# A change to a kernel

A Trainium2 kernel in Tile. Each change is traced through the code before it is run; then its result is given, and at the end why.

## The inputs

From the reference program:

~~~python
D_MODEL = 1024
BATCH = 1
SEQ = 512
DEPTH = 2
N_MIXERS = 2
D_PLE = 256
D_FF = 2816
RMS_EPS = 1e-6
SSD_EXPAND = 2
SSD_D_INNER = SSD_EXPAND * D_MODEL
SSD_HEAD_DIM = 64
SSD_HEADS = SSD_D_INNER // SSD_HEAD_DIM
SSD_GROUPS = 8
SSD_D_STATE = 128
SSD_CONV = 5
SSD_CHUNK = 128
SSD_BC = SSD_GROUPS * SSD_D_STATE
SSD_CONV_DIM = SSD_D_INNER + 4 * SSD_BC
SSD_IN_DIM = SSD_D_INNER + SSD_CONV_DIM + 2 * SSD_HEADS
GRID_W = 64
NA_HEAD_DIM = 64
NA_HEADS = D_MODEL // NA_HEAD_DIM
NA_WIN_ROWS = 8
NA_WIN_COLS = 16
NA_QBLOCK_COLS = 16
NA_KBLOCK_COLS = NA_QBLOCK_COLS + NA_WIN_COLS
NA_RPB_ROWS = 2 * NA_WIN_ROWS - 1
NA_RPB_COLS = 2 * NA_WIN_COLS - 1
N_SSD_LAYERS = (DEPTH + 1) // 2
N_NA_LAYERS = DEPTH // 2
kernel_name = "bidir_hybrid_ssd_natten_macaron"
~~~

The reference program's inputs, by name, type and shape:

~~~text
x: float32 [1, 512, 1024]
p: float32 [2, 1, 512, 256]
ffn1_norm: float32 [2, 1024]
ffn1_w_gu: float32 [2, 1024, 5632]
ffn1_w_down: float32 [2, 2816, 1024]
mix_norm: float32 [2, 1024]
ffn2_norm: float32 [2, 1024]
ffn2_w_gu: float32 [2, 1024, 5632]
ffn2_w_down: float32 [2, 2816, 1024]
ple_norm: float32 [2, 1024]
ple_w_gate: float32 [2, 1024, 1024]
ple_w_proj: float32 [2, 256, 1024]
ple_post_norm: float32 [2, 1024]
ssd_w_in: float32 [1, 1024, 8256]
ssd_conv_w: float32 [1, 5, 6144]
ssd_conv_b: float32 [1, 6144]
ssd_dt_bias: float32 [1, 2, 32]
ssd_a_log: float32 [1, 2, 32]
ssd_d: float32 [1, 32]
ssd_norm: float32 [1, 2048]
ssd_w_out: float32 [1, 2048, 1024]
na_w_qkv: float32 [1, 1024, 3072]
na_q_norm: float32 [1, 64]
na_k_norm: float32 [1, 64]
na_rpb: float32 [1, 16, 15, 31]
na_w_out: float32 [1, 1024, 1024]
~~~

## The kernel

This version passes the check below. Parts that the changes do not touch are left out, as marked.

~~~python
from contextlib import ExitStack
import concourse.bass as bass
import concourse.tile as tile
from concourse import mybir
from concourse._compat import with_exitstack
F32 = mybir.dt.float32
F32R = mybir.dt.float32r
I32 = mybir.dt.int32
AF = mybir.ActivationFunctionType
ALU = mybir.AluOpType
AX = mybir.AxisListType
P = 128
T = 512
D = 1024
KD = D // P
DEPTH = 2
FF = 2816
NF = FF // P
FIRST = ((0, 6), (6, 10), (10, 14), (14, 18), (18, 22))
OTHERS = ((0, 4), (4, 8), (8, 12), (12, 16), (16, 22))
HT = T // 2
EPS = 1e-6
NH = 32
NG = 8
NC = T // P
NEG = -1.0e30
SCRATCH = 1024
FILL = 12288 - 10016
C_G1, C_GM, C_G2, C_GP, C_GQ = 0, 16, 32, 48, 64
C_SN = 80
C_D = 96
C_CW = 112
C_CB = 352
C_DTB, C_NQ, C_NK = 400, 401, 402
C_N = 403
M_LE, M_GE, M_GT, M_LT, M_ID, M_BLK, M_SEL = 0, 128, 256, 384, 512, 640, 768
M_N = 896
KC0 = (0, 8, 24, 32)
VAR = (0, 1, 1, 2)
TURN = (0, 3, 1, 4, 5, 2, 6)
def ffn_order(chunks):
# ... lines 42 to 45 left out
    for c in range(1, len(chunks)):
        a, b = chunks[c]
        blocks = [(p, i) for p in range(a // 2, b // 2) for i in TURN]
        begun = d = 4 if c == 1 else 0
        for n, (p, i) in enumerate(blocks):
            yield "block", p, i
            while d < KD and (d - begun + 1) * len(blocks) <= (KD - begun) * (n + 1):
# ... lines 53 to 58 left out
def trunk(ctx, tc, A, out):
    nc = tc.nc
    v, s, g, te, sy = nc.vector, nc.scalar, nc.gpsimd, nc.tensor, nc.sync
    cp = ctx.enter_context(tc.tile_pool(name="cp", bufs=1))
    sp = ctx.enter_context(tc.tile_pool(name="sp", bufs=12))
    fp = ctx.enter_context(tc.tile_pool(name="fp", bufs=1))
    v.memset(fp.tile([P, FILL // 4], F32, name="fill")[:, :1], 0.0)
    wp = ctx.enter_context(tc.tile_pool(name="wp", bufs=4))
    bp = ctx.enter_context(tc.tile_pool(name="bp", bufs=1))
    ps = ctx.enter_context(tc.tile_pool(name="ps", bufs=2, space=bass.MemoryType.PSUM))
    dp = ctx.enter_context(tc.tile_pool(name="dp", bufs=1, space=bass.MemoryType.DRAM))
    uid = [0]
    def nm(t):
        uid[0] += 1
        return f"{t}{uid[0]}"
    def sm(shape, dt=F32):
        return sp.tile([P] + list(shape), dt, name=nm("sm"), tag="sm", bufs=12)
    def slot(tag, bufs):
        return lambda dt=F32: bp.tile([P, T], dt, name=nm(tag), tag=tag, bufs=bufs)
    hs, t2, sc, sq = slot("hs", 8), slot("t2", 7), slot("sc", 15), slot("sq", 4)
    def md(dt=F32):
        return bp.tile([P, 2, T], dt, name=nm("md"), tag="md", bufs=24)
    def xa(dt=F32R):
        return md(dt)
    def rt(dt=F32):
        return bp.tile([P, T], dt, name=nm("rt"), tag="rt", bufs=3)
    def bank(tag, bufs):
        return ps.tile([P, T], F32, name=nm("ps"), tag=tag, bufs=bufs)
    mm_bank = lambda: bank("mm", 5)
    px_bank = lambda: bank("px", 3)
    cst = cp.tile([P, C_N], F32, name="cst")
    h = [hs() for _ in range(KD)]
    msk = cp.tile([P, M_N], F32, name="msk")
    ones_d = cp.tile([P, P], F32, name="ones_d")
    v.memset(ones_d, 1.0 / D)
    mean = {}
    for scale in (1.0, 4.0, 0.5):
        mean[scale] = cp.tile([P, P], F32R, name=f"mean{len(mean)}")
        s.mul(out=mean[scale], in_=ones_d, mul=scale)
    idle = ps.tile([P, T], F32, name="idle", tag="px", bufs=3)
    for _ in range(14):
        te.matmul(out=idle[:, :P], lhsT=ones_d, rhs=ones_d, start=True, stop=True)
    warm = cp.tile([P, 1], F32, name="warm")
    ident = msk[:, M_ID:M_ID + P]
    def col(i):
        return cst[:, i:i + 1]
    def park(k):
        hd = dp.tile([P, T], F32, name=nm("hd"))
        sy.dma_start(out=hd, in_=h[k])
        h[k] = None
        return hd
    def fetch(k, hd):
        h[k] = hs()
        sy.dma_start(out=h[k], in_=hd)
    stop = A.get("stage", 4 * DEPTH)
    def plan():
        for i in range(stop):
            l, w = divmod(i, 4)
            if w in (0, 2):
                gu, gw, dn = [A[f"w_{x}{2 * l + w // 2}"] for x in ("gu", "gw", "dn")]
                chunks = FIRST if i == 0 else OTHERS
                plain = chunks[0][1]
                def ahead(p, i_):
                    if i_ == 0:
                        yield "g", [gw[p - plain // 2, x, y] for x, y in ((1, 0), (0, 0), (1, 1), (0, 1))]
                    yield "s", (p, i_)
                for what, *a in ffn_order(chunks):
                    if what == "plain":
                        for x in range(2):
                            yield "u", gu[a[0], x]
                            if 2 * a[0] + x == (6 if i == 0 else 3):
                                for n in range(3):
                                    yield from ahead(plain // 2, n)
                    elif what == "block":
                        yield "o", a
                        if a[1] in TURN[4:] and a[0] < NF // 2 - 1:
                            yield from ahead(a[0] + 1, TURN.index(a[1]) - 4)
                    elif what in ("down", "pair"):
                        b = chunks[a[0]]
                        for d in range(a[1], a[1] + 1 + (what == "pair")):
                            yield "u", dn[d, :, b[0] * P:b[1] * P]
                    elif w == 2:
                        for n in range(2):
                            yield "u", A["w_proj"][l, n]
            elif w == 3:
                for n in range(KD):
                    yield "u", A["w_gate"][l, n]
            elif l % 2 == 0:
                for n in range(65):
                    yield "u", A["w_in"][n]
                for x in range(2):
                    for d in range(KD):
                        yield "u", A["w_out"][d, :, x * 1024:(x + 1) * 1024]
            else:
                for n in range(24):
                    yield "u", A["w_qkv"][n]
                for d in range(KD):
                    yield "u", A["w_ao"][d]
    todo = list(plan())
    loads = [x for what, a in todo if what in "gu"
             for x in (zip(a, ("wr", "wr", "md", "md")) if what == "g" else [(a, "wr")])]
    todo = iter(todo)
    raws, ready, splits, group, blocks = [], [], [], [], {}
    waiting = {"wr": 0, "md": 0}
    def load_unit():
        src, tag = loads.pop(0)
        raw = wp.tile([P, 1024], F32, name=nm("wr"), tag="wr", bufs=4) if tag == "wr" else wide()
        n = src.shape[-1]
        sy.dma_start(out=raw[:, :n], in_=src)
        raws.append((raw, n, tag))
        waiting[tag] += 1
    def take():
        if not raws:
            load_unit()
        raw, n, tag = raws.pop(0)
        waiting[tag] -= 1
        return raw, n
    def top_up():
        while loads and waiting[loads[0][1]] < {"wr": 3, "md": 2}[loads[0][1]]:
            load_unit()
    def split_raw(raw, n):
        hi = wp.tile([P, 1024], F32R, name=nm("wh"), tag="wh", bufs=3)
        splits.append(s.copy(out=hi[:, :n], in_=raw[:, :n]))
        lo = wp.tile([P, 1024], F32R, name=nm("wl"), tag="wl", bufs=3)
        split_raw.low = v.tensor_sub(out=lo[:, :n], in0=raw[:, :n], in1=hi[:, :n])
        ready.append((hi, lo))
    def wide():
        return md().rearrange("p a b -> p (a b)")
    def prep_next():
        item = next(todo, None)
        if item is None:
            return False
        what, a = item
        if what == "u":
            split_raw(*take())
        elif what == "g":
            group[:] = [take()[0] for _ in range(4)]
        elif what == "s":
            p, i = a
            a21, a11, a22, a12 = group
            with tc.issue_after(split_raw.low.ins):
                if i == 0:
                    blocks[p] = {0: a11, 2: a21, 3: wide(), 4: a12, 6: a22}
                    v.tensor_add(out=blocks[p][3], in0=a21, in1=a22)
                elif i == 1:
                    blocks[p][1] = blocks[p][5] = wide()
                    v.tensor_sub(out=blocks[p][1], in0=blocks[p][3], in1=a11)
                else:
                    v.tensor_sub(out=a21, in0=a11, in1=a21)
        else:
            p, i = a
            if i == 5:
                form_fifth(p)
            split_raw(blocks[p][i], 1024)
            if i == 1:
                unformed.add(p)
        top_up()
        return True
    unformed = set()
    def form_fifth(p):
        if p in unformed:
            unformed.discard(p)
            b = blocks[p]
            v.tensor_sub(out=b[5], in0=b[4], in1=b[5])
    def unit(last=False):
        while (not last or not ready) and len(ready) < 3 and prep_next():
            pass
        return ready.pop(0)
    def ahead(norm):
        with tc.issue_after(norm.ss.last.ins):
            for _ in range(4):
                prep_next()
    def part(xp, x, cols):
        return xp[x][:, cols] if isinstance(xp, tuple) else xp[:, x, cols]
    def gemm(pt, w, pairs, first=True, last=True, off=0, cols=slice(0, T), behind=False):
        hi, lo = w
        n = len(pairs)
        for k, xp in enumerate(pairs):
            sl = slice((off + k) * P, (off + k + 1) * P)
            m = te.matmul(out=pt, lhsT=hi[:, sl], rhs=part(xp, 0, cols), start=first and k == 0, stop=False)
            if behind and k == 0:
                tc.keep_in_program_order(m)
            te.matmul(out=pt, lhsT=hi[:, sl], rhs=part(xp, 1, cols), start=False, stop=False)
            gemm.last = te.matmul(out=pt, lhsT=lo[:, sl], rhs=part(xp, 0, cols), start=False,
                                  stop=last and k == n - 1)
    def side_by_side(pts, pairs, mid=None, at=4, then=None):
        ws = [unit() for _ in pts]
        k = len(pairs) - 1
        for pt, w in zip(pts, ws):
            c = min(at, k) if mid and pt is pts[-1] else k
            gemm(pt, w, pairs[:c], last=False)
            if mid and pt is pts[-1] and at <= k:
                mid()
            if then and c < k:
                gemm(pt, w, pairs[c:c + 1], first=False, last=False, off=c)
                then()
                c += 1
            if c < k:
                gemm(pt, w, pairs[c:k], first=False, last=False, off=c)
        for pt, w in zip(pts, ws):
            gemm(pt, w, pairs[k:], first=False, off=k)
        if mid and at > k:
            mid()
    def split(dst, src, gain):
        if gain is None:
            cast = s.copy(out=dst[:, 0, :], in_=src)
            split.low = v.tensor_sub(out=dst[:, 1, :], in0=src, in1=dst[:, 0, :])
        else:
            cast = s.activation(out=dst[:, 0, :], in_=src, func=AF.Copy, scale=gain)
            split.low = v.scalar_tensor_tensor(out=dst[:, 1, :], in0=src, scalar=gain, in1=dst[:, 0, :],
                                               op0=ALU.mult, op1=ALU.subtract)
        return cast
    def newton_rsqrt(m, y, a):
        v.tensor_scalar(out=y.bitcast(I32), in0=m.bitcast(I32), scalar1=1, scalar2=None, op0=ALU.arith_shift_right)
        v.tensor_scalar(out=y.bitcast(I32), in0=y.bitcast(I32), scalar1=-1, scalar2=0x5F3759DF,
                        op0=ALU.mult, op1=ALU.add)
        for _ in range(3):
            v.tensor_mul(out=a, in0=y, in1=y)
            v.scalar_tensor_tensor(out=a, in0=a, scalar=-0.5, in1=m, op0=ALU.mult, op1=ALU.mult)
            last = v.scalar_tensor_tensor(out=y, in0=a, scalar=1.5, in1=y, op0=ALU.add, op1=ALU.mult)
        return last
    def seeded_rsqrt(m, y, a):
        s.activation(out=y, in_=m, func=AF.Ln)
        s.activation(out=y, in_=y, func=AF.Exp, scale=-0.5)
        s.activation(out=a, in_=y, func=AF.Square)
        v.scalar_tensor_tensor(out=a, in0=a, scalar=-0.5, in1=m, op0=ALU.mult, op1=ALU.mult)
        v.scalar_tensor_tensor(out=y, in0=a, scalar=1.5, in1=y, op0=ALU.add, op1=ALU.mult)
    class SumSq:
        def __init__(self):
            self.acc = None
        def add(self, src, fast=False):
            q = sq()
            s.activation(out=q, in_=src, func=AF.Square)
            if self.acc is None:
                self.acc = q
            else:
                (v if fast else g).tensor_add(out=self.acc, in0=self.acc, in1=q)
        def begin(self, scale=1.0, eps=EPS, behind=None):
            self.scale, self.hi, self.lo = scale, sq(F32R), rt(F32R)
            cast = s.copy(out=self.hi, in_=self.acc)
            with tc.issue_after((behind or cast).ins):
                s.preload_act_table_set("natural_log_exp_and_others")
            self.last = v.scalar_tensor_tensor(out=self.lo, in0=self.acc, scalar=eps * D / (scale * P), in1=self.hi,
                                               op0=ALU.add, op1=ALU.subtract)
        def spread(self, follows=None):
            pt = px_bank()
            for k, x in enumerate((self.hi, self.lo)):
                te.matmul(out=pt, lhsT=mean[self.scale], rhs=x, start=k == 0, stop=k == 1)
            y, a = rt(), self.acc
            s.activation(out=y, in_=pt, func=AF.Ln)
            s.activation(out=y, in_=y, func=AF.Exp, scale=-0.5)
            square = s.activation(out=a, in_=y, func=AF.Square)
            if follows is not None:
                with tc.issue_after(square.ins):
                    s.preload_act_table(follows)
            v.scalar_tensor_tensor(out=a, in0=a, scalar=-0.5, in1=pt, op0=ALU.mult, op1=ALU.mult)
            v.scalar_tensor_tensor(out=y, in0=a, scalar=1.5, in1=y, op0=ALU.add, op1=ALU.mult)
            self.y = y
        def end(self):
            return self.y
    class Norm:
        def __init__(self, gain, alloc=xa):
            self.gain = gain
            self.alloc = alloc
            self.ss = SumSq()
            self.pairs = []
        def prep(self, k, count=True):
            pr = self.alloc()
            self.last_cast = split(pr, h[k], col(self.gain + k))
            self.pairs.append(pr)
            if count:
                self.count(k)
        def count(self, k, fast=False):
            self.ss.add(h[k], fast=fast or k == KD - 1)
        def begin(self, half=False):
            if half:
                self.ss.begin(4.0, 4.0 * EPS)
            else:
                self.ss.begin()
        def spread(self, follows):
            self.ss.spread(follows)
        def end(self):
            return self.ss.end()
    def ffn(norm, nxt, between=None, first=None, at=4):
        R = [None]
        mids = {}
        held = []
        def mid():
            norm.begin()
            ahead(norm)
# ... lines 349 to 382 left out
        def activate(f, pg, pu):
            gm = t2()
            v.tensor_mul(out=gm, in0=pg, in1=R[0])
            s.activation(out=gm, in_=gm, func=AF.Silu)
            um = t2()
            v.tensor_mul(out=um, in0=pu, in1=R[0])
            v.tensor_mul(out=um, in0=um, in1=gm)
            m = md(F32R)
            split(m, um, None)
            mids[f] = m
        xs = [[None] * 4 for _ in range(7)]
        spare = []
        def sc_r():
            return bp.tile([P, T], F32R, name=nm("sc"), tag="sc", bufs=15)
# ... lines 397 to 419 left out
            def room():
                if kk < 3:
                    return sc_r(), sc_r()
                m = md(F32R)
                return m[:, 0, :], m[:, 1, :]
# ... lines 425 to 432 left out
        def block(p, i):
# ... lines 434 to 458 left out
            def whole(to, more=False):
                half = [to[:, j * HT:(j + 1) * HT] for j in range(2)]
                for j, o in enumerate(half):
                    if more:
                        first = v.tensor_add(out=o, in0=pt[j][:, HT:], in1=o)
                    else:
                        first = s.copy(out=o, in_=pt[j][:, HT:])
                for j, o in enumerate(half):
                    with tc.issue_after(first.ins):
                        whole.last = v.tensor_add(out=o, in0=pt[j][:, :HT], in1=o)
            if i in (0, 1):
# ... lines 470 to 473 left out
                if i == 0:
                    with tc.issue_after(whole.last.ins):
                        form_fifth(p)
            elif i == 3:
                k["q"] = t2()
                s.copy(out=k["q"], in_=pt[0])
            elif i in (5, 4):
                to = "u" if i == 5 else "s"
                v.tensor_add(out=k[to], in0=pt[0], in1=k[to])
                s.activation(out=k[to], in_=k[to], func=AF.Silu)
            elif i == 2:
                whole(k["q"], True)
                v.tensor_mul(out=k["q"], in0=k["q"], in1=k["u"])
                k["hl"] = md(F32R), md(F32R)
                for j in range(2):
                    mids[2 * p + j] = tuple(y[:, j, :] for y in k["hl"])
                halve(k["hl"], k["q"], slice(HT, T))
            else:
                w = t2()
                whole(w)
                v.tensor_mul(out=k["s"], in0=w, in1=k["s"])
                halve(k["hl"], k["s"], slice(0, HT))
        def halve(hl, x, c):
            x = x.rearrange("p (j t) -> p j t", j=2)
            s.copy(out=hl[0][:, :, c], in_=x)
            v.tensor_sub(out=hl[1][:, :, c], in0=x, in1=hl[0][:, :, c])
        made, left, owed = None, [0, 1, 2, 3], []
        chunks = FIRST if first else OTHERS
        for what, *a in ffn_order(chunks):
            if what == "plain":
                if left and R[0] is not None:
                    sums(left.pop(0))
                gate_up(a[0])
            elif what == "block":
                if between and a in ([chunks[-1][0] // 2, 0], [NF // 2 - 1, 4]):
                    next(between)
# ... lines 510 to 513 left out
                owed = []
            elif what == "between":
                made = between and next(between)
            else:
                c, d = a
                last = c == len(chunks) - 1
                mine = [mids[f] for f in range(*chunks[c])]
                if what == "pair":
                    pts = [(mm_bank if d else px_bank)() for _ in range(2)]
                    side_by_side(pts, mine)
                    owed += [(d, pts[0]), (d + 1, pts[1])]
                    continue
                pt = mm_bank() if last else px_bank()
                gemm(pt, unit(last and d == KD - 1), mine)
                v.scalar_tensor_tensor(out=h[d], in0=pt, scalar=0.5, in1=h[d], op0=ALU.mult, op1=ALU.add)
                if last:
# ... lines 530 to 533 left out
    def ple_proj(l):
# ... lines 535 to 547 left out
        for n in range(KD):
            if n % 4 == 0:
                w = unit()
            pt = mm_bank()
            gemm(pt, w, prs, off=2 * (n % 4))
            if n % 2 == 0:
                cur = xa(F32)
            dst = cur[:, n % 2, :]
            s.copy(out=dst, in_=pt)
            ss.add(dst)
            pp.append(dst)
        def finish():
            r3 = ss.end()
            for n in range(KD):
                pp[n] = (pp[n], r3)
        yield pp, (lambda: ss.begin(4.0, 4.0 * EPS)), ss.spread, finish
    def ple(l, norm, pp, nxt):
        halves = (slice(0, T // 2), slice(T // 2, T))
        def gate(n, pt, R, cs):
            if isinstance(pp[n], tuple):
                p_, r3 = pp[n]
                tc.keep_in_program_order(
                    v.scalar_tensor_tensor(out=p_, in0=p_, scalar=col(C_GQ + 8 * l + n), in1=r3, op0=ALU.mult,
                                           op1=ALU.mult))
                pp[n] = p_
            u = t2()[:, cs]
            v.tensor_mul(out=u, in0=pt, in1=R[:, cs])
            s.activation(out=u, in_=u, func=AF.Tanh)
            v.scalar_tensor_tensor(out=u, in0=u, scalar=1.0, in1=pp[n][:, cs], op0=ALU.add, op1=ALU.mult)
            v.tensor_add(out=h[n][:, cs], in0=h[n][:, cs], in1=u)
        R = None
        for n in range(KD):
            if n == KD - 1 and nxt is done:
                w = unit()
                for x, cs in enumerate(halves):
                    pt = mm_bank()
                    gemm(pt[:, cs], w, norm.pairs, cols=cs)
                    gate(n, pt[:, cs], R, cs)
                    (sy, s)[x].dma_start(out=out[:, n, cs], in_=h[n][:, cs])
                continue
            pt = mm_bank()
            w = unit(n == KD - 1)
            c = 1 if n == 1 else KD
            gemm(pt, w, norm.pairs[:c], last=c == KD, behind=n == 0)
            if n == 1:
                norm.spread(AF.Tanh)
                gemm(pt, w, norm.pairs[c:], first=False, off=c)
            if n == 0:
                norm.begin(half=True)
                held = pt
                continue
            if n == 1:
                R = norm.end()
                gate(0, held, R, slice(0, T))
                nxt(0)
            for cs in ((slice(0, T),) if n < KD - 1 else halves):
                gate(n, pt[:, cs], R, cs)
            nxt(n)
    def ssd(norm, nxt):
        ccw = cp.tile([P, 288], F32, name="ccw")
        v.tensor_scalar(out=ccw, in0=cst[:, C_CW:C_CW + 288], scalar1=0.5, scalar2=None, op0=ALU.mult)
        ea = cp.tile([P, 64], F32, name="ea")
        sy.dma_start(out=ea, in_=A["alog"].to_broadcast([P, 64]))
        ones_t = cp.tile([P, P], F32, name="ones_t")
        v.memset(ones_t, 1.0)
        hk = list(h)
        hd = [park(k) for k in range(KD)]
        ptd = mm_bank()
        gemm(ptd, unit(), norm.pairs)
        norm.begin()
        pt0, w0 = mm_bank(), unit()
        gemm(pt0, w0, norm.pairs[:1], last=False)
        norm.spread(None)
        tc.keep_in_program_order(s.activation(out=ea, in_=ea, func=AF.Exp))
        R = norm.end()
        gemm(pt0, w0, norm.pairs[1:], first=False, off=1)
        keep = md()
        dtk = keep[:, 0, :].rearrange("p (c k) -> p c k", c=NC)
        cum = keep[:, 1, :256].rearrange("p (d c h) -> p d c h", d=2, c=NC)
        dte = keep[:, 1, 256:].rearrange("p (d c h) -> p d c h", d=2, c=NC)
        cdec = cp.tile([P, 3, 2, 32], F32, name="cdec")
        crow = dp.tile([2, NH, T], F32, name="crow")
        vrow = dp.tile([2, NH, T], F32, name="vrow")
        zf = t2()
        v.tensor_mul(out=zf[:64], in0=ptd[:64], in1=R[:64])
        s.activation(out=zf[:64], in_=zf[:64], func=AF.Identity, bias=cst[:64, C_DTB:C_DTB + 1])
        xn = []
        for k in range(KD):
            t = t2()
            v.scalar_tensor_tensor(out=t, in0=hk[k], scalar=col(norm.gain + k), in1=R, op0=ALU.mult, op1=ALU.mult)
            xn.append(md(F32R))
            split(xn[k], t, None)
            if k == 5:
                prep_next()
        def steps():
            c4 = lambda ap: ap.rearrange("p (c k) -> p c k", c=NC)
            pt = px_bank()
            for c in range(NC):
                te.transpose(out=pt[:, c * 64:(c + 1) * 64], in_=zf[:64, c * P:(c + 1) * P], identity=ident[:64, :64])
            z, e, q, acc = [sc()[:, :256] for _ in range(4)]
            s.copy(out=z, in_=pt[:, :256])
            v.scalar_tensor_tensor(out=e, in0=z, scalar=-1.0, in1=z, op0=ALU.mult, op1=ALU.max)
            s.activation(out=e, in_=e, func=AF.Exp, scale=-1.0)
            v.tensor_scalar(out=q, in0=e, scalar1=2.0, scalar2=None, op0=ALU.add)
            v.reciprocal(out=q, in_=q)
            g.tensor_mul(out=e, in0=e, in1=q)
            g.tensor_mul(out=q, in0=e, in1=e)
            v.tensor_scalar(out=acc, in0=q, scalar1=1.0 / 15, scalar2=None, op0=ALU.mult)
            for i in (13, 11, 9, 7, 5, 3):
                v.scalar_tensor_tensor(out=acc, in0=acc, scalar=1.0 / i, in1=q, op0=ALU.add, op1=ALU.mult)
            v.scalar_tensor_tensor(out=acc, in0=acc, scalar=1.0, in1=e, op0=ALU.add, op1=ALU.mult)
            v.tensor_scalar(out=z, in0=z, scalar1=0.0, scalar2=None, op0=ALU.max)
            v.scalar_tensor_tensor(out=dtk[:, :, :64], in0=c4(acc), scalar=2.0, in1=c4(z), op0=ALU.mult, op1=ALU.add)
            v.tensor_scalar(out=dtk[:, :, 64:], in0=dtk[:, :, :64], scalar1=1.0e-37, scalar2=None, op0=ALU.max)
            steps.log = s.activation(out=dtk[:, :, 64:], in_=dtk[:, :, 64:], func=AF.Ln)
            da = c4(q)
            v.scalar_tensor_tensor(out=da, in0=dtk[:, :, :64], scalar=-1.0,
                                   in1=ea.unsqueeze(1).to_broadcast([P, NC, 64]), op0=ALU.mult, op1=ALU.mult)
            yield
            pc = px_bank()
            for i, (mk, o) in enumerate(((M_LE, 0), (M_GE, 32), (M_GT, 0), (M_LT, 32))):
                te.matmul(out=pc[:, i * P:(i + 1) * P], lhsT=msk[:, mk:mk + P], rhs=da[:, :, o:o + 32],
                          start=True, stop=True)
            s.copy(out=keep[:, 1, :256], in_=pc[:, :256])
            s.activation(out=keep[:, 1, 256:], in_=pc[:, 256:], func=AF.Exp)
            pz = px_bank()
            te.matmul(out=pz[:, :256], lhsT=ones_t, rhs=da, start=True, stop=True)
            for st in range(3):
                for dr in range(2):
                    c = st if dr == 0 else 3 - st
                    s.activation(out=cdec[:, st, dr, :], in_=pz[:, c * 64 + dr * 32:c * 64 + dr * 32 + 32], func=AF.Exp)
            v.tensor_mul(out=dte, in0=dte, in1=dtk[:, :, :64].rearrange("p c (d h) -> p d c h", d=2))
            pr = px_bank()
            rowt = sc()
            for dr in range(2):
                te.transpose(out=pr[:, dr * P:(dr + 1) * P], in_=keep[:, 1, dr * P:(dr + 1) * P], identity=ident)
            s.copy(out=rowt[:, :256], in_=pr[:, :256])
            s.activation(out=rowt[:, 256:], in_=pr[:, :256], func=AF.Exp)
            def lines(to, x):
                for c in range(NC):
                    sy.dma_start(out=to[:, :, cs(c)].rearrange("d h t -> h d t"),
                                 in_=rowt[c * 32:(c + 1) * 32, x:x + 256].rearrange("h (d t) -> h d t", d=2))
            lines(crow, 0)
            yield
            lines(vrow, 256)
            yield
        ydram = dp.tile([16, P, T], F32, name="ydram")
        ss = SumSq()
        def conv(src, ct, dst, after=None):
            a = t2()
            w = lambda j: ccw[:, j * 48 + ct:j * 48 + ct + 1]
            conv.tap = s.activation(out=a, in_=src, func=AF.Identity, scale=w(2), bias=ccw[:, 240 + ct:241 + ct])
            if after:
                with tc.issue_after(conv.tap.ins):
# ... lines 702 to 707 left out
            def close():
                th = t2()
                with tc.issue_after(steps.log.ins):
                    tanhs.append(s.activation(out=th, in_=a, func=AF.Tanh))
                v.scalar_tensor_tensor(out=dst, in0=th, scalar=1.0, in1=a, op0=ALU.add, op1=ALU.mult)
            return close
        tanhs = []
        def project(gi):
# ... lines 716 to 719 left out
            for i in range(8):
                raw = gi == 0 and i < 3
                if gi == 0 and i == 0:
                    pt = pt0
                else:
                    pt, w = mm_bank(), unit()
                    c = 6 if gi == 0 and i == 6 else KD
                    gemm(pt, w, (norm.pairs if raw else xn)[:c], last=c == KD)
                    if c < KD:
                        with tc.issue_after(gemm.last.ins):
                            next(sizes)
                        gemm(pt, w, xn[c:], first=False, off=c)
                if gi > 1 and i == 0:
                    yield
                if i < 6:
                    if raw:
                        xb = t2()
                        v.tensor_mul(out=xb, in0=pt, in1=R)
# ... lines 738 to 745 left out
                if i > 5:
                    th = t2()
                    s.activation(out=th, in_=pt, func=AF.Tanh, scale=0.5)
                    v.scalar_tensor_tensor(out=zt[:, i - 6, :], in0=th, scalar=1.0, in1=pt, op0=ALU.add, op1=ALU.mult)
                yield bt, ct_, xt, zt
        def bc4(ap):
            return ap.unsqueeze(2).to_broadcast([P, 4, 64])
        def f4(ap):
            return ap.rearrange("p (a b) -> p a b", a=4)
        cs = lambda c: slice(c * P, (c + 1) * P)
        def expo(gi, j):
            hd, dr = 4 * gi + j // 2, j % 2
            cb = hs()
            sy.dma_start(out=cb, in_=crow[dr, hd:hd + 1, :].to_broadcast([P, T]))
            e = sc()
            for c in range(NC):
                s.activation(out=e[:, cs(c)], in_=cb[:, cs(c)], func=AF.Relu, scale=-1.0,
                             bias=cum[:, dr, c, hd:hd + 1])
            for c in range(NC):
                s.activation(out=e[:, cs(c)], in_=e[:, cs(c)], func=AF.Exp, scale=-1.0,
                             bias=dtk[:, c, 64 + dr * 32 + hd:65 + dr * 32 + hd])
            return e
        def spaced(j):
            with tc.issue_after(conv.tap.ins):
                return expo(0, j)
        def scan(gi, bt, ct_, xt, zt, e0):
            h0 = 4 * gi
            es = list(e0)
            def need(n):
                while len(es) <= min(7, n + (gi == 0)):
                    es.append(spaced(len(es)) if gi == 0 else expo(gi, len(es)))
            def masked(j):
                g.tensor_mul(out=es[j], in0=es[j], in1=cbm[j % 2])
                if j % 2:
                    g.tensor_add(out=es[j - 1], in0=es[j - 1], in1=es[j])
            tok = []
            for c in range(NC):
                pt = px_bank() if c % 2 == 0 else mm_bank()
                srcs = [xt[:, 0], xt[:, 1]] + [bt[:, dr] for dr in range(2) if c != 3 - 3 * dr]
                w_ = P * len(srcs)
                for i, src in enumerate(srcs):
                    te.transpose(out=pt[:, cs(i)], in_=src[:, cs(c)], identity=ident)
                if c % 2 == 0:
                    tk = md()
                copied[:] = [s.copy(out=tk[:, c % 2, :w_], in_=pt[:, :w_])]
                tok.append(tk[:, c % 2, :])
            if gi == NG - 1:
# ... lines 793 to 849 left out
            def within(j):
                pd = px_bank()
                for c in range(NC):
                    for hh in range(2):
                        o = (2 * j + hh) * 64
                        te.matmul(out=pd[hh * 64:(hh + 1) * 64, cs(c)], lhsT=tok[c][:, o:o + 64],
                                  rhs=es[4 * j + 2 * hh][:, cs(c)], start=c == 0, stop=c == NC - 1)
                y = sc()
                v.scalar_tensor_tensor(out=y, in0=xt[:, j, :], scalar=col(C_D + 2 * gi + j), in1=pd,
                                       op0=ALU.mult, op1=ALU.add)
                return y
# ... lines 861 to 882 left out
                def finish():
                    v.tensor_mul(out=y, in0=y, in1=zt[:, j, :])
                    ss.add(y)
                    if gi == NG - 1:
                        late.append(y)
                    else:
                        sy.dma_start(out=ydram[2 * gi + j], in_=y)
# ... lines 890 to 920 left out
        def row(k, pr):
            if k in rows:
                return rows.pop(k)
            yt = pr[:, 1, :].bitcast(F32)
            sy.dma_start(out=yt, in_=ydram[k])
            return yt
        def early_rows():
            for k in range(6):
                rows[k] = t2()
                sy.dma_start(out=rows[k], in_=ydram[k])
            for k in (6, 7):
                held_[k] = md(F32R)
                rows[k] = row(k, held_[k])
        def later_rows():
            for k in range(8, 14):
                rows[k] = t2()
                sy.dma_start(out=rows[k], in_=ydram[k])
        held_, row_cast, casts = {}, [], {}
        copied = []
        def pairs_of(ks):
            res = []
            for k in ks:
                pr = held_.pop(k) if k in held_ else md(F32R)
                yt = row(k, pr) if k < 14 else late[k - 14]
                cast = casts[k] = split(pr, yt, col(C_SN + k))
                if k < 6:
                    row_cast[:] = [cast, split.low]
                res.append(pr)
            return res
# ... lines 950 to 974 left out
        def count(gi, i):
            if gi == NG - 1:
                return 1
            if gi:
                return int(0 < i < 7)
            return (0, 0, 1, 1, 1, 1, 2, 1)[i]
        before = None
# ... lines 982 to 1041 left out
    def attention(norm, nxt):
        hd = [park(k) for k in range(KD)]
        gqk = cp.tile([P, 1], F32, name="gqk")
        v.scalar_tensor_tensor(out=gqk, in0=col(C_NQ), scalar=0.125, in1=col(C_NK), op0=ALU.mult, op1=ALU.mult)
        kz, stacked = [], {}
        R = None
        sel_ = sc(F32R)
        sel = sel_[:, :P]
        s.copy(out=sel, in_=msk[:, M_SEL:M_SEL + P])
        def stack(src, a):
            kt = md(F32R)
            for x in range(2):
                sy.dma_start(out=kt[x * 64:(x + 1) * 64].bitcast(F32), in_=src[a * 64:(a + 1) * 64])
            return kt
        unlaid = []
        def lay(j, kn):
            if j < 2:
                stacked[j] = [stack(kn.bitcast(F32), a) for a in range(2)]
            else:
                kz[j] = dp.tile([P, 2, T], F32, name=nm("kd"))
                sy.dma_start(out=kz[j], in_=kn.bitcast(F32))
        def keys(js):
            nonlocal R
            raw, sq_, wait = [], [], []
            for j in js:
                if j == 7:
                    yield
                if j == 0:
                    pts = [mm_bank(), mm_bank()]
                    side_by_side(pts, norm.pairs, norm.begin, 7)
                    wait += enumerate(pts)
                if j < 2:
                    continue
                pt = mm_bank()
                if j == 2:
                    w = unit()
                    norm.spread(None)
                    R = norm.end()
# ... lines 1080 to 1107 left out
            rkd = dp.tile([8, T], F32, name=nm("rkd"))
# ... lines 1109 to 1130 left out
        row_factor = cp.tile([P, NC], F32, name="row_factor")
        def turn_factor():
            pr = px_bank()
            for c in range(NC):
                te.transpose(out=pr[:, c * 64:(c + 1) * 64], in_=R[:64, c * P:(c + 1) * P], identity=ident[:64, :64])
            s.copy(out=row_factor, in_=pr[:, :256].rearrange("p (c k) -> p c k", c=NC)[:, :, 0])
# ... lines 1137 to 1150 left out
        def half_gemm(pt, w, half):
            gemm(pt, w, norm.pairs[4 * half:4 * half + 4], first=half == 0, last=half == 1, off=4 * half,
                 behind=True)
        def project(j):
# ... lines 1155 to 1168 left out
            qs = [bp.tile([P, T], F32R, name=nm("hs"), tag="hs", bufs=8) for _ in range(2)]
# ... lines 1170 to 1172 left out
            for a in range(2):
                r_ = slice(a * 64, (a + 1) * 64)
                qt = bp.tile([P, T], F32R, name=nm("hs"), tag="hs", bufs=8)
# ... lines 1176 to 1207 left out
        def attend(j):
            bias, qk, rq = made.pop(j)
            st, pT = {}, {}
            def scores(bs):
                pscore = [px_bank() for _ in range(2)]
                for n, b in enumerate(bs):
                    for (qt, kt), p in zip(qk, pscore):
                        for y in range(2):
                            te.matmul(out=p[:, n * 256:(n + 1) * 256], lhsT=qt[:, b * P:(b + 1) * P],
                                      rhs=kt[:, y, KC0[b] * 8:KC0[b] * 8 + 256], start=y == 0 and n == 0,
                                      stop=y == 1 and n == 1)
                for n, b in enumerate(bs):
                    soften(b, [p[:, n * 256:(n + 1) * 256] for p in pscore])
# ... lines 1221 to 1240 left out
            def turn(b):
                pp = (px_bank, mm_bank)[b % 2]()
                x = st.pop(b)
                for i in range(4):
                    te.transpose(out=pp[:, i * P:(i + 1) * P], in_=x[:, i * P:(i + 1) * P], identity=ident)
                y = pT[b] = sc()
                s.copy(out=y, in_=pp)
            def weigh(po):
                vk = by_token[j // 2]
                for b in (3, 0, 2, 1):
                    y = pT.pop(b)
                    for u in range(2):
                        for a in range(2):
                            i = 2 * a + u
                            te.matmul(out=po[a * 64:(a + 1) * 64, b * P:(b + 1) * P],
                                      lhsT=vk[b][u][:, (j % 2) * P + a * 64:(j % 2) * P + (a + 1) * 64],
                                      rhs=y[:, i * P:(i + 1) * P], start=b == 3 and u == 0, stop=b == 1 and u == 1)
# ... lines 1258 to 1265 left out
            if j % 2 == 0:
                yield
            po = mm_bank()
            weigh(po)
            op = opr[j] = md(F32R)
# ... lines 1271 to 1273 left out
        def out_start():
            for d in range(4):
                pt, w = mm_bank(), unit()
                gemm(pt, w, opr[:3], last=False, behind=True)
                yield
                gemm(pt, w, opr[3:6], first=False, last=False, off=3, behind=True)
                outs.append((pt, w))
                yield
# ... lines 1282 to 1290 left out
        for j in range(9):
            beside = project(j) if j < 8 else out_start()
            for n, _ in enumerate(beside):
                due = (j, n) == (0, 1) or n in (1, 3) and 0 < j < 6 and (j, n) != (5, 3)
                if due and (j, n) != (1, 1):
# ... lines 1296 to 1305 left out
        for d in range(KD):
            if d < 4:
                pt, w = outs[d]
                gemm(pt, w, opr[6:], first=False, off=6)
            else:
                pt = mm_bank()
                gemm(pt, unit(d == KD - 1), opr)
            fetch(d, hd[d])
            v.tensor_add(out=h[d], in0=pt, in1=h[d])
            nxt(d)
    done = lambda d: sy.dma_start(out=out[:, d, :], in_=h[d])
    gains = [c + 8 * l for l in range(DEPTH) for c in (C_G1, C_GM, C_G2, C_GP)]
    n = Norm(C_G1)
    begun = [(loads.pop(0)[0], wp.tile([P, 1024], F32, name=nm("wr"), tag="wr", bufs=4)) +
             tuple(md(F32R).rearrange("p a b -> p (a b)") for _ in range(2)) for _ in range(4)]
    s.dma_start(out=cst[:, :C_GM], in_=A["cst"][:, :C_GM])
    s.activation(out=warm, in_=ones_d[:, 0:1], func=AF.Silu)
    for _ in begun:
        next(todo)
    def half(x):
        return slice(512 * x, 512 * x + 512)
    def bring(u, x):
        sy.dma_start(out=begun[u][1][:, half(x)], in_=begun[u][0][:, half(x)])
    def cut(u, x):
        src, raw, hi, lo = begun[u]
        cast = s.copy(out=hi[:, half(x)], in_=raw[:, half(x)])
        v.tensor_sub(out=lo[:, half(x)], in0=raw[:, half(x)], in1=hi[:, half(x)])
        return cast
    order = (0, (0, 0), (1, 0), 1, (2, 0), (3, 0), 2, 3, (0, 1), (1, 1), 4, 5, (2, 1), (3, 1), 6, 7)
    for o in order:
        if isinstance(o, int):
            sy.dma_start(out=h[o], in_=A["x"][:, o, :])
        else:
            bring(*o)
    top_up()
    sy.dma_start(out=cst[:, C_GM:], in_=A["cst"][:, C_GM:])
    sy.dma_start(out=msk, in_=A["msk"])
    for o in order:
        if isinstance(o, int):
            n.prep(o, False)
        else:
            last_cut = cut(*o)
    def first(pts, pairs):
        done_ = [0] * 4
        here, cut_ = 0, [0] * 4
        for o in order:
            if isinstance(o, int):
                here = o + 1
            else:
                cut_[o[0]] += 1
            for u in range(4):
                while done_[u] < min(here, 4 * cut_[u]):
                    k = done_[u]
                    gemm(pts[u], begun[u][2:], pairs[k:k + 1], first=k == 0, last=k == KD - 1, off=k)
                    done_[u] += 1
        prep_next()
        with tc.issue_after(splits[-1].ins):
            for k in range(KD):
                n.count(k, True)
        while len(ready) < 3:
            prep_next()
    for i in range(stop):
        l, w = divmod(i, 4)
        last = i == stop - 1
        m = None if last else Norm(gains[i + 1], (lambda: md(F32R)) if w == 2 else xa)
        nxt = done if last else m.prep
        if w == 0:
            ffn(n, nxt, first=first if i == 0 else None, at=8)
        elif w == 1:
            (ssd if l % 2 == 0 else attention)(n, nxt)
        elif w == 2:
            pp = ffn(n, nxt, ple_proj(l))
        else:
            ple(l, n, pp, nxt)
        n = m
def prepare(inp):
    import numpy as np
    def units(w):
        k, n = w.shape[0] // P, w.shape[1] // P
        return w.reshape(k, P, n, P).transpose(2, 1, 0, 3).reshape(n, P, k * P)
    f = {k: np.asarray(a) for k, a in inp.items()}
    o = {}
    o["x"] = f["x"][0].T.reshape(KD, P, T).transpose(1, 0, 2)
    p = f["p"][:, 0].reshape(DEPTH, 8, 64, 2, P)
    o["p"] = p.transpose(0, 4, 3, 2, 1).reshape(DEPTH, P, 2, T)
    for i in (1, 2):
        gu = f[f"ffn{i}_w_gu"]
        for l in range(DEPTH):
            k = 2 * l + i - 1
            plain = (OTHERS if k else FIRST)[0][1]
            g_ = units(gu[l]).reshape(2, NF, P, 1024).transpose(1, 0, 2, 3)
            o[f"w_gu{k}"] = g_[:plain]
            gw = g_[plain:].reshape((NF - plain) // 2, 2, 2, P, 2, 512).transpose(0, 2, 4, 3, 1, 5)
            o[f"w_gw{k}"] = gw.reshape((NF - plain) // 2, 2, 2, P, 1024)
            o[f"w_dn{k}"] = units(f[f"ffn{i}_w_down"][l])
    o["w_gate"] = np.stack([units(f["ple_w_gate"][l]) for l in range(DEPTH)])
    o["w_proj"] = np.stack([units(f["ple_w_proj"][l]).reshape(2, 4, P, 256).transpose(0, 2, 1, 3).reshape(2, P, 1024)
                            for l in range(DEPTH)])
    wi = f["ssd_w_in"][0]
    wi = units(np.concatenate([wi, np.zeros((D, 64), wi.dtype)], 1))
    order = [64]
    for gi in range(NG):
        order += [32 + gi, 48 + gi, 40 + gi, 56 + gi, 16 + 2 * gi, 17 + 2 * gi, 2 * gi, 2 * gi + 1]
    o["w_in"] = wi[order]
    o["w_out"] = units(f["ssd_w_out"][0])
    wq = units(f["na_w_qkv"][0])
    order = list(range(8, 16))
    wv = f["na_w_qkv"][0][:, 2 * D:].reshape(2, 4, P, 4, 256).transpose(3, 0, 2, 1, 4).reshape(8, P, 4 * 256)
    wq = np.concatenate([wq[:16], wv])
    for j in range(8):
        order += [j, 16 + j]
    o["w_qkv"] = wq[order]
    o["w_ao"] = units(f["na_w_out"][0])
    cst = np.zeros((P, C_N), np.float32)
    cols = lambda a: a.reshape(-1, P).T
    for l in range(DEPTH):
        for c, nme in ((C_G1, "ffn1_norm"), (C_GM, "mix_norm"), (C_G2, "ffn2_norm"), (C_GP, "ple_norm"),
                       (C_GQ, "ple_post_norm")):
            cst[:, c + 8 * l:c + 8 * l + 8] = cols(f[nme][l])
    cst[:, C_SN:C_SN + 16] = cols(f["ssd_norm"][0])
    cst[:, C_D:C_D + 16] = cols(np.repeat(f["ssd_d"][0], 64))
    for j in range(5):
        cst[:, C_CW + 48 * j:C_CW + 48 * (j + 1)] = cols(f["ssd_conv_w"][0, j])
    cst[:, C_CB:C_CB + 48] = cols(f["ssd_conv_b"][0])
    cst[:64, C_DTB] = f["ssd_dt_bias"][0].reshape(-1)
    cst[:, C_NQ] = np.concatenate([f["na_q_norm"][0]] * 2)
    cst[:, C_NK] = np.concatenate([f["na_k_norm"][0]] * 2)
    o["cst"] = cst
    o["alog"] = f["ssd_a_log"][0].reshape(1, 64)
    i = np.arange(P)
    msk = np.zeros((P, M_N), np.float32)
    msk[:, M_LE:M_LE + P] = i[:, None] <= i
    msk[:, M_GE:M_GE + P] = i[:, None] >= i
    msk[:, M_GT:M_GT + P] = i[:, None] > i
    msk[:, M_LT:M_LT + P] = i[:, None] < i
    msk[:, M_ID:M_ID + P] = i[:, None] == i
    msk[:, M_BLK:M_BLK + P] = (i[:, None] // 64 == i // 64) / 64.0
    for j in range(8):
        for a in range(2):
            msk[a * 64:(a + 1) * 64, M_SEL + 16 * j + 2 * j + a] = 1.0 / 64
    o["msk"] = msk
    rpb = f["na_rpb"][0]
    qi, r, kj, kr = np.ix_(np.arange(16), np.arange(8), np.arange(32), np.arange(8))
    b = np.full((16, 3, 16, 8, 32, 8), NEG, np.float32)
    for var, blk in ((0, 0), (1, 1), (2, 3)):
        qc, kc = 16 * blk + qi, KC0[blk] + kj
        w0 = np.clip(qc - 8, 0, 48)
        ok = np.broadcast_to((kc >= w0) & (kc < w0 + 16), (16, 8, 32, 8))
        rr = np.broadcast_to(kr - r + 7, ok.shape)
        cr = np.broadcast_to(np.clip(kc - qc + 15, 0, 30), ok.shape)
        b[:, var][:, ok] = rpb[:, rr[ok], cr[ok]]
    o["bias"] = b.reshape(8, 2, 3, P, 256).transpose(0, 3, 1, 2, 4).reshape(8, P, 6, 256)
    return {k: np.ascontiguousarray(a) for k, a in o.items()}
def kernel(**inputs):
    import numpy as np
    import concourse.bacc as bacc
    from concourse.bass_utils import run_bass_kernel_spmd
    arrays = {f"in_{k}_dram": a for k, a in prepare(inputs).items()}
    nc = bacc.Bacc("TRN2", target_bir_lowering=False, num_devices=1, dynamic_dma_scratch_size=SCRATCH)
    A = {k[3:-5]: nc.dram_tensor(k, a.shape, mybir.dt.from_np(a.dtype), kind="ExternalInput").ap()
         for k, a in arrays.items()}
    out = nc.dram_tensor("out_0_dram", (P, KD, T), F32, kind="ExternalOutput").ap()
    with tile.TileContext(nc) as tc:
        trunk(tc, A, out)
    r = run_bass_kernel_spmd(nc, [arrays], core_ids=[0])
    y = np.asarray(r.results[0]["out_0_dram"])
    return np.ascontiguousarray(y.reshape(P, KD, 64, 8).transpose(3, 2, 1, 0).reshape(1, T, D))
~~~

## The check

Each version is built for the chip and then run in the instruction-level simulator with its race detector on. The run must end, and the outputs must be finite and agree with the reference within bounds. A version can fail by a data race, a semaphore race, a deadlock, NaN or inf, wrong values, a read of memory that it has not written, or a refusal by the build. The simulator fills memory that was never written with NaN and refuses most reads of bytes that still belong to an earlier tile. Tile gives a tile its slot at its first write; tiles of one tag take their slots in the order in which the code first writes them, while other ready work may be reordered; a deadlock over slots is found when the kernel is built.

## Change 1, to the kernel above

~~~diff
--- before.py
+++ after.py
@@ -145,7 +145,7 @@
                     yield "u", A["w_gate"][l, n]
             elif l % 2 == 0:
                 for n in range(65):
-                    yield "u", A["w_in"][n]
+                    yield "n" if n == 1 else "u", A["w_in"][n]
                 for x in range(2):
                     for d in range(KD):
                         yield "u", A["w_out"][d, :, x * 1024:(x + 1) * 1024]
@@ -155,7 +155,7 @@
                 for d in range(KD):
                     yield "u", A["w_ao"][d]
     todo = list(plan())
-    loads = [x for what, a in todo if what in "gu"
+    loads = [x for what, a in todo if what in "gun"
              for x in (zip(a, ("wr", "wr", "md", "md")) if what == "g" else [(a, "wr")])]
     todo = iter(todo)
     raws, ready, splits, group, blocks = [], [], [], [], {}
@@ -191,6 +191,14 @@
         what, a = item
         if what == "u":
             split_raw(*take())
+        elif what == "n":
+            raw, _ = take()
+            scaled = wp.tile([P, 1024], F32, name=nm("wh"), tag="wh", bufs=3)
+            for k in range(KD):
+                sl = slice(k * P, k * P + 64)
+                scale_ = s.activation(out=scaled[:, sl], in_=raw[:, sl], func=AF.Copy, scale=col(C_GM + k))
+            splits.append(scale_)
+            ready.append((scaled, scaled))
         elif what == "g":
             group[:] = [take()[0] for _ in range(4)]
         elif what == "s":
@@ -612,15 +620,22 @@
         v.memset(ones_t, 1.0)
         hk = list(h)
         hd = [park(k) for k in range(KD)]
-        ptd = mm_bank()
-        gemm(ptd, unit(), norm.pairs)
+        pt0 = mm_bank()
+        gemm(pt0, unit(), norm.pairs)
         norm.begin()
-        pt0, w0 = mm_bank(), unit()
-        gemm(pt0, w0, norm.pairs[:1], last=False)
+        ptd, wd = mm_bank(), unit()
+        pds = [ptd[x * 64:(x + 1) * 64, :T // 2] for x in range(2)]
+        toks = [slice(x * (T // 2), (x + 1) * (T // 2)) for x in range(2)]
+        def narrow(ks):
+            for k in ks:
+                sl = slice(k * P, k * P + 64)
+                for o, cols in zip(pds, toks):
+                    te.matmul(out=o, lhsT=wd[0][:, sl], rhs=hk[k][:, cols], start=k == 0, stop=k == KD - 1)
+        narrow(range(2))
         norm.spread(None)
         tc.keep_in_program_order(s.activation(out=ea, in_=ea, func=AF.Exp))
         R = norm.end()
-        gemm(pt0, w0, norm.pairs[1:], first=False, off=1)
+        narrow(range(2, KD))
         keep = md()
         dtk = keep[:, 0, :].rearrange("p (c k) -> p c k", c=NC)
         cum = keep[:, 1, :256].rearrange("p (d c h) -> p d c h", d=2, c=NC)
@@ -629,8 +644,9 @@
         crow = dp.tile([2, NH, T], F32, name="crow")
         vrow = dp.tile([2, NH, T], F32, name="vrow")
         zf = t2()
-        v.tensor_mul(out=zf[:64], in0=ptd[:64], in1=R[:64])
-        s.activation(out=zf[:64], in_=zf[:64], func=AF.Identity, bias=cst[:64, C_DTB:C_DTB + 1])
+        for x, (o, cols) in enumerate(zip(pds, toks)):
+            v.tensor_mul(out=zf[x * 64:(x + 1) * 64, :T // 2], in0=o, in1=R[x * 64:(x + 1) * 64, cols])
+        s.activation(out=zf[:, :T // 2], in_=zf[:, :T // 2], func=AF.Identity, bias=cst[:, C_DTB:C_DTB + 1])
         xn = []
         for k in range(KD):
             t = t2()
@@ -643,7 +659,8 @@
             c4 = lambda ap: ap.rearrange("p (c k) -> p c k", c=NC)
             pt = px_bank()
             for c in range(NC):
-                te.transpose(out=pt[:, c * 64:(c + 1) * 64], in_=zf[:64, c * P:(c + 1) * P], identity=ident[:64, :64])
+                te.transpose(out=pt[:, c * 64:(c + 1) * 64], in_=zf[c // 2 * 64:c // 2 * 64 + 64, c % 2 * P:(c % 2 + 1) * P],
+                             identity=ident[c // 2 * 64:c // 2 * 64 + 64, c // 2 * 64:c // 2 * 64 + 64])
             z, e, q, acc = [sc()[:, :256] for _ in range(4)]
             s.copy(out=z, in_=pt[:, :256])
             v.scalar_tensor_tensor(out=e, in0=z, scalar=-1.0, in1=z, op0=ALU.mult, op1=ALU.max)
@@ -1406,6 +1423,7 @@
     order = [64]
     for gi in range(NG):
         order += [32 + gi, 48 + gi, 40 + gi, 56 + gi, 16 + 2 * gi, 17 + 2 * gi, 2 * gi, 2 * gi + 1]
+    order[:2] = order[1::-1]
     o["w_in"] = wi[order]
     o["w_out"] = units(f["ssd_w_out"][0])
     wq = units(f["na_w_qkv"][0])
@@ -1427,7 +1445,7 @@
     for j in range(5):
         cst[:, C_CW + 48 * j:C_CW + 48 * (j + 1)] = cols(f["ssd_conv_w"][0, j])
     cst[:, C_CB:C_CB + 48] = cols(f["ssd_conv_b"][0])
-    cst[:64, C_DTB] = f["ssd_dt_bias"][0].reshape(-1)
+    cst[:, C_DTB] = np.concatenate([f["ssd_dt_bias"][0].reshape(-1)] * 2)
     cst[:, C_NQ] = np.concatenate([f["na_q_norm"][0]] * 2)
     cst[:, C_NK] = np.concatenate([f["na_k_norm"][0]] * 2)
     o["cst"] = cst
~~~

### Trace

1. The diff, hunk by hunk.
- plan(): unit 1 of `w_in` is marked "n"; `loads` accepts "gun", so it still loads into tag "wr".
- prep_next(): a new "n" branch writes an F32 tile `scaled` of tag "wh" with eight ScalarE activations and takes no "wl" tile.
- ssd(): `pt0` takes the first unit in one gemm; `ptd` takes the second through `narrow`, plain fp32 matmuls on `hk` into two partition halves of one "mm" bank.
- `zf` becomes [128, 256]; the bias covers 128 partitions.
- steps(): the four transposes read `zf` at partition 0 or 64; the output stays in `pt` of tag "px".
- prepare(): `order[:2]` is swapped; the `C_DTB` column is doubled.

2. Unit order. `order` starts [64, 32, 48, ...]. `order[1::-1]` is [32, 64], so unit 0 is 32 and unit 1 is 64, the dt weights: columns 8192 to 8255 of 8256, padded with 64 zeros. The first `unit()` feeds `pt0`, the second is the "n" unit. project() still uses `pt = pt0` at `gi == 0 and i == 0` and continues with unit 48. The order is consistent.

3. The "n" branch. In units(), block k of `raw` holds rows k·128+p on partition p and 128 output columns, the first 64 real. `sl` runs 0:64, 128:192, up to 896:960. The scale `col(C_GM + k)` is columns 16 to 23, the mix_norm of layer 0. ssd runs at i = 1, where `gains[1]` is `C_GM`, so this is the gain the Norm used before. The DMA `cst[:, C_GM:]` writes those columns at the start. Are unwritten bytes of `scaled` read? `narrow` uses the same `slice(k * P, k * P + 64)` on `wd[0]` and never touches `wd[1]`. No gap is read. The tile is 4096 bytes per partition like `hi`, with the same `bufs=3`, so "wh" demand is unchanged and "wl" demand falls by one.

4. `narrow` by hand. k = 0: matmul into `ptd[0:64, :256]` with tokens 0:256, start true; then `ptd[64:128, :256]` with tokens 256:512, start true. k = 1 to 6: both without start. k = 7: both stop. Does the second start clear the first group's bits? The Trainium skill, "PSUM — Partial Sum Buffer", states that a first matmul clears the bank only on the quadrants it writes, and that groups in different quadrants are independent. The first group owns quadrants 0 and 1, the second 2 and 3. Both use K = 128, so they differ in column tile only, as in `within`. The matmuls of `norm.spread` between k = 1 and k = 2 go to a "px" bank. Both operands are F32, M = 64, N = 256. The sums are intact.

5. Lifetime of `hk`. park() copies `h[k]` to DRAM and drops the name; `hk` keeps the tiles. The new reads come in program order before the `xn` loop, which reads `hk[k]` later. The next "hs" allocation in the printed code is `cb` in expo(), which depends on `crow`, itself downstream of `ptd`. No slot cycle arises. The "mm" tag holds two live banks, as before.

6. `zf`. x = 0: out `zf[0:64, :256]`, in0 `ptd[0:64, :256]`, in1 `R[0:64, 0:256]`. x = 1: all three start at partition 64, with `R[64:128, 256:512]`. `R` comes from a matmul with the constant `mean` matrix, so every partition holds the same row. One input is in PSUM and one in SBUF. The activation reads `zf[:, :256]`, fully written by the two multiplies, and `cst[:, C_DTB]` repeats the 64 biases on partitions 64 to 127. The value is R·Σ g·h·W plus bias, the same as before.

7. Transpose indices.
- c = 0: `zf[0:64, 0:128]`, `ident[0:64, 0:64]`, out `pt[:, 0:64]`, tokens 0:128.
- c = 1: `zf[0:64, 128:256]`, same identity, out `pt[:, 64:128]`, tokens 128:256.
- c = 2: `zf[64:128, 0:128]`, `ident[64:128, 64:128]`, out `pt[:, 128:192]`, tokens 256:384.
- c = 3: `zf[64:128, 128:256]`, out `pt[:, 192:256]`, tokens 384:512.
The diagonal block of `ident` is an identity, and both operands of each transpose start on the same partition. The token mapping matches what `c4` expects.

8. The bank of those transposes. `pt = px_bank()` is one tile [128, 512] F32, 2 KiB per partition, one bank. All four transposes write partitions 0 to 127, at bytes 0 to 1023. Can two of them be in the bank together? The Trainium skill, "TensorE: Matmul & The Clock Gate", states that a transpose is a matmul, that the row tile comes from the start partition of the SBUF operands, and that matmuls in distinct row groups run concurrently. c = 0 and 1 are at row 0 with K = 64; c = 2 and 3 are at row 64. Before the change all four sat at row 0. The Trainium skill, "PSUM — Partial Sum Buffer", states that different row tiles cannot access one bank at the same time, that software must synchronise them, and that two such writes into one bank and quadrant raise the collision error; disjoint columns do not help. What separates c = 1 from c = 2? They are neighbours on TensorE. They write disjoint columns, both wait on the same Identity activation, and neither reads the other's output. Tile gives two TensorE instructions queue order only, and the loop adds no wait and no second bank. In-order start and end do not prevent overlap. The pair shares all four quadrants of the bank with nothing ordering them: a PSUM bank conflict.

9. Remaining places. `s.copy(out=z, in_=pt[:, :256])` reads only written columns and follows all four writes as a cross-engine dependency. Removing the gemm over `norm.pairs[1:]` drops no wait, since the full `pt0` gemm reads all pairs. `splits` receives an instruction, used as `splits[-1].ins` only in first(). The ssd lines 702 to 1041 are partly left out, so other uses of `splits` or "hs" there cannot be checked.

10. Weighing. Unit order, gain, accumulation bits, initialised reads and slots all close. One fault stands: the transposes for c = 1 and c = 2 write one "px" bank from row tiles 0 and 64 without a wait, on every schedule. The arithmetic is otherwise right, so the forecast is a PSUM bank conflict reported as a data race. Less likely are a refusal at build of the same pair, or a pass if the check does not flag it.

Verdict before the run: it fails with a data race (chance of passing: 17 in 100).

### Result

The version failed with a data race.

~~~text
PsumBankConflict: PSUM bank conflict (core 0): PE WRITE(ps604_3549) and the earlier PE WRITE(ps604_3549) both use PSUM bank 2, partitions 0-31, and nothing orders them: the earlier instruction is PE instruction #1988 and engine PE is only synchronized with PE instructions through #1962. PSUM collision: two Tensor Engine matmuls from different row tiles (stationary operands at SBUF partitions 0 and 64, tiling mode 64x128) write the same PSUM bank quadrant (partitions 0-127 and 0-127) without ordering. The PE array runs different row tiles of one tiling mode concurrently; on trn2 this is NRT error 1004 (PSUM_COLLISION) at 4 or more fp32 columns per matmul and silently wrong sums at 1-2 columns.
Prior Instruction I-3551 :  PE Matmult out=[dt.float32@ps604_3549_set+64:[[512, 128], [1, 64]]] in=[dt.float32@msk_86_set+512:[[896, 64], [1, 64]], dt.float32@t2577_3465_set+128:[[512, 64], [1, 128]]] start_tensor_calc=True stop_tensor_calc=True is_transpose=True tile_size=(64, 128) tile_position=(0, 0) 
Current Instruction I-3552 :  PE Matmult out=[dt.float32@ps604_3549_set+128:[[512, 128], [1, 64]]] in=[dt.float32@msk_86_set+57920:[[896, 64], [1, 64]], dt.float32@t2577_3465_set+32768:[[512, 64], [1, 128]]] start_tensor_calc=True stop_tensor_calc=True is_transpose=True tile_size=(64, 128) tile_position=(64, 0) 
~~~

## Trying a fix

Step 8 found this: I-3551 is c = 1 (`zf` partition 0, columns from 64) and I-3552 is c = 2 (partition 64, columns from 128), both in ps604_3549, bank 2. One row tile must serve all writes, so each 128-column block of `zf` is transposed over all 128 partitions.

~~~diff
--- before.py
+++ after.py
@@ -659,9 +659,9 @@
             c4 = lambda ap: ap.rearrange("p (c k) -> p c k", c=NC)
             pt = px_bank()
-            for c in range(NC):
-                te.transpose(out=pt[:, c * 64:(c + 1) * 64], in_=zf[c // 2 * 64:c // 2 * 64 + 64, c % 2 * P:(c % 2 + 1) * P],
-                             identity=ident[c // 2 * 64:c // 2 * 64 + 64, c // 2 * 64:c // 2 * 64 + 64])
+            for x in range(2):
+                te.transpose(out=pt[:, x * P:(x + 1) * P], in_=zf[:, x * P:(x + 1) * P], identity=ident)
             z, e, q, acc = [sc()[:, :256] for _ in range(4)]
-            s.copy(out=z, in_=pt[:, :256])
+            s.copy(out=z.rearrange("p (a x k) -> p a x k", a=2, x=2),
+                   in_=pt[:, :256].rearrange("p (x a k) -> p a x k", x=2, a=2))
             v.scalar_tensor_tensor(out=e, in0=z, scalar=-1.0, in1=z, op0=ALU.mult, op1=ALU.max)
             s.activation(out=e, in_=e, func=AF.Exp, scale=-1.0)
~~~

Both transposes start at partition 0 with K = 128, so no two row tiles meet in the bank. Block x yields chunks x and x + 2, and the copy puts them back in the order 0, 1, 2, 3. All 128 partitions of `zf[:, :256]` are written, and no bank or slot is added. The risks are the permuted view in the copy and a second fault in `narrow` or the left-out lines that the first message hid; both look small. Chance of passing: 86 in 100.

The patched version passed the check.

The run confirms the patch as a whole; it was not run on a chip. It cures the fault: all transposes now use one row tile. It gives up only the 64-row tiles of the transposes. "columns from 64" and "columns from 128" are columns of the output; `zf` is read from columns 128 and 0. "One row tile must serve all writes" is too strong: separate banks would also do. No other printed place shows the slip.

## Why change 1 failed

The deciding rule stands in the message and in the PSUM page that step 8 cites: different row tiles of one tiling mode must not write one bank and quadrant at once, and software must order them. The original loop was protected by reading `zf[:64]` throughout, one row tile. A chip would be harmed too: with 64 fp32 columns, overlap gives error 1004 by both sources (not run).

The trace in hindsight. Step 8 decided it: it took the row tile from the operands' start partition, placed all four writes in one "px" bank, and named the pair. The result settles the doubt of step 10: the checker flags the pair as a race rather than refusing it at build or passing it. The patched version keeps `narrow`, the "n" branch and the two-half `zf`, which supports steps 2 to 6 in the simulator. It replaces the transposes of step 7, whose indices for c = 1 and c = 2 are borne out by the offsets in the message. Steps 2, 5 and 9 rested partly on left-out lines of `project`, `scan` and the rest of `ssd`.

To carry over. When a change moves matmul or transpose operands to another SBUF start partition, list the row tile and the PSUM bank and quadrants of each neighbouring TensorE write. Two row tiles of one tiling mode writing one bank and quadrant need separate PSUM tiles, a wait or an explicit drain, even with disjoint columns; where the layout allows it, a single row tile also does.
